# Placement of the state-space output-map computation in the vector engine's per-layer schedule

A Trainium2 kernel in raw Bass, reviewed for correctness before it was run.

## The reference

~~~python
import math
import jax, jax.numpy as jnp
from jax import lax
import numpy as np
D_MODEL = 1024
BATCH = 1
SEQ = 256
DEPTH = 2
HEAD_DIM = 64
D_MIX = D_MODEL
SSM_WIDTH = D_MIX // 4
SSM_CH = 16
SSM_GROUPS = SSM_WIDTH // SSM_CH
SSM_STATE = 64
ATTN_HEADS = (D_MIX - SSM_WIDTH) // (2 * HEAD_DIM)
MLA_HEADS = ATTN_HEADS
MLA_NOPE = HEAD_DIM
MLA_ROPE = HEAD_DIM // 2
MLA_V = HEAD_DIM
MLA_Q_RANK = 192
MLA_KV_RANK = 128
NSA_HEADS = ATTN_HEADS
NSA_KV_HEADS = 2
NSA_REP = NSA_HEADS // NSA_KV_HEADS
NSA_DIM = HEAD_DIM
CMP_BLOCK = 32
CMP_STRIDE = 16
SEL_BLOCK = 64
SEL_TOPN = 8
WINDOW = 256
REL_BUCKETS = 32
REL_MAX_DIST = 128
XATTN_HEADS = 4
XATTN_DIM = D_MODEL // XATTN_HEADS
MEM_TOKENS = 256
FF_DENSE = 2816
N_EXPERTS = 8
TOP_K = 2
FF_EXPERT = 3584
Q_BLOCK = 128
ROPE_THETA = 10000.0
EPS = 1e-6
NEG_INF = -1e30
FORCE = 1e9
N_DENSE = (DEPTH + 1) // 2
N_MOE = DEPTH // 2
MLA_WIDTH = MLA_HEADS * MLA_V
NSA_WIDTH = NSA_HEADS * NSA_DIM
IN_SPLITS = (SSM_WIDTH, MLA_Q_RANK, MLA_KV_RANK, MLA_ROPE, NSA_HEADS * NSA_DIM,
             6 * NSA_KV_HEADS * NSA_DIM, 3 * NSA_HEADS)
IN_COLS = sum(IN_SPLITS)
kernel_name = "hymba_s5_mla_nsa_moe_trunk"
def rmsnorm(x, g):
    xf = x.astype(jnp.float32)
    y = xf * lax.rsqrt(jnp.mean(xf * xf, axis=-1, keepdims=True) + EPS)
    return (y * g.astype(jnp.float32)).astype(x.dtype)
def softmax32(s):
    return jax.nn.softmax(s.astype(jnp.float32), axis=-1)
def t5_bucket(dist):
    n = jnp.maximum(dist, 0)
    exact = REL_BUCKETS // 2
    nf = jnp.maximum(n, exact).astype(jnp.float32)
    large = exact + (jnp.log(nf / exact) / math.log(REL_MAX_DIST / exact)
                     * (REL_BUCKETS - exact)).astype(jnp.int32)
    return jnp.where(n < exact, n, jnp.minimum(large, REL_BUCKETS - 1))
def rope_tables(seq, dim):
    pos = jnp.arange(seq, dtype=jnp.float32)
    inv = 1.0 / (ROPE_THETA ** (jnp.arange(0, dim, 2, dtype=jnp.float32) / dim))
    ang = pos[:, None] * inv[None, :]
    return jnp.cos(ang), jnp.sin(ang)
def apply_rope(x, cos, sin):
    half = x.shape[-1] // 2
    xf = x.astype(jnp.float32)
    x1, x2 = xf[..., :half], xf[..., half:]
    return jnp.concatenate([x1 * cos - x2 * sin, x2 * cos + x1 * sin], axis=-1).astype(x.dtype)
def _cplx_combine(e1, e2):
    a1r, a1i, b1r, b1i = e1
    a2r, a2i, b2r, b2i = e2
    ar = a2r * a1r - a2i * a1i
    ai = a2r * a1i + a2i * a1r
    br = a2r * b1r - a2i * b1i + b2r
    bi = a2r * b1i + a2i * b1r + b2i
    return (ar, ai, br, bi)
def ssm_mixer(u, a_re, a_im, b_re, b_im, c_re, c_im, d, log_dt, w_glu):
    f32 = jnp.float32
    bsz, seq, _ = u.shape
    ug = u.astype(f32).reshape(bsz, seq, SSM_GROUPS, SSM_CH)
    dt = jnp.exp(log_dt.astype(f32))[:, None]
    lr, li = a_re.astype(f32), a_im.astype(f32)
    mag = jnp.exp(lr * dt)
    ab_r, ab_i = mag * jnp.cos(li * dt), mag * jnp.sin(li * dt)
    den = lr * lr + li * li
    nr = ab_r - 1.0
    f_r = (nr * lr + ab_i * li) / den
    f_i = (ab_i * lr - nr * li) / den
    br, bi = b_re.astype(f32), b_im.astype(f32)
    bb_r = f_r[..., None] * br - f_i[..., None] * bi
    bb_i = f_r[..., None] * bi + f_i[..., None] * br
    bu_r = jnp.einsum('bsgc,gpc->bsgp', ug, bb_r)
    bu_i = jnp.einsum('bsgc,gpc->bsgp', ug, bb_i)
    a_r = jnp.broadcast_to(ab_r, bu_r.shape)
    a_i = jnp.broadcast_to(ab_i, bu_r.shape)
    _, _, h_r, h_i = lax.associative_scan(_cplx_combine, (a_r, a_i, bu_r, bu_i), axis=1)
    y = (jnp.einsum('bsgp,gcp->bsgc', h_r, c_re.astype(f32))
         - jnp.einsum('bsgp,gcp->bsgc', h_i, c_im.astype(f32))
         + d.astype(f32).reshape(SSM_GROUPS, SSM_CH) * ug)
    y = jax.nn.gelu(y.reshape(bsz, seq, SSM_WIDTH)).astype(u.dtype)
    return y * jax.nn.sigmoid(y @ w_glu)
def mla_mixer(cq, ckv, kr, q_norm, w_uq, kv_norm, w_ukv, cos, sin):
    bsz, seq, _ = cq.shape
    q = (rmsnorm(cq, q_norm) @ w_uq).reshape(bsz, seq, MLA_HEADS, MLA_NOPE + MLA_ROPE)
    q_nope = q[..., :MLA_NOPE]
    q_rope = apply_rope(q[..., MLA_NOPE:], cos[:, None, :], sin[:, None, :])
    kv = (rmsnorm(ckv, kv_norm) @ w_ukv).reshape(bsz, seq, MLA_HEADS, MLA_NOPE + MLA_V)
    k_nope, v = kv[..., :MLA_NOPE], kv[..., MLA_NOPE:]
    k_rope = apply_rope(kr, cos, sin)
    scale = (MLA_NOPE + MLA_ROPE) ** -0.5
    kpos = jnp.arange(seq)
    def block(i):
        qs = i * Q_BLOCK
        qn = lax.dynamic_slice_in_dim(q_nope, qs, Q_BLOCK, axis=1)
        qr = lax.dynamic_slice_in_dim(q_rope, qs, Q_BLOCK, axis=1)
        s = (jnp.einsum('bqhd,bkhd->bhqk', qn, k_nope)
             + jnp.einsum('bqhr,bkr->bhqk', qr, k_rope)).astype(jnp.float32) * scale
        t = qs + jnp.arange(Q_BLOCK)
        s = jnp.where(kpos[None, :] <= t[:, None], s, NEG_INF)
        p = softmax32(s).astype(v.dtype)
        return jnp.einsum('bhqk,bkhd->bqhd', p, v)
    o = lax.map(block, jnp.arange(seq // Q_BLOCK))
    return o.transpose(1, 0, 2, 3, 4).reshape(bsz, seq, MLA_WIDTH)
def nsa_compress(k, pe, w1, w2):
    bsz, seq, g, dh = k.shape
    ratio = CMP_BLOCK // CMP_STRIDE
    n_chunk = seq // CMP_STRIDE
    nbc = n_chunk - ratio + 1
    ch = k.reshape(bsz, n_chunk, CMP_STRIDE, g, dh)
    blocks = jnp.concatenate([ch[:, j:j + nbc] for j in range(ratio)], axis=2)
    blocks = blocks + pe[None, None, :, None, :]
    flat = blocks.transpose(0, 1, 3, 2, 4).reshape(bsz, nbc, g, CMP_BLOCK * dh)
    return jax.nn.gelu(flat @ w1) @ w2
def nsa_mixer(q, kv, gate_logits, cmp_pe, cmp_w1, cmp_w2, rel_bias):
    f32 = jnp.float32
    bsz, seq, _ = q.shape
    G, R, dh = NSA_KV_HEADS, NSA_REP, NSA_DIM
    dt = q.dtype
    q = q.reshape(bsz, seq, G, R, dh)
    kv = kv.reshape(bsz, seq, 6, G, dh)
    k_cr, v_cr, k_sl, v_sl, k_wn, v_wn = [kv[:, :, j] for j in range(6)]
    gates = jax.nn.sigmoid(gate_logits.astype(f32)).reshape(bsz, seq, 3, G, R).astype(dt)
    k_c = nsa_compress(k_cr, cmp_pe[0], cmp_w1[0], cmp_w2[0])
    v_c = nsa_compress(v_cr, cmp_pe[1], cmp_w1[1], cmp_w2[1])
    nbc = k_c.shape[1]
    nbs = seq // SEL_BLOCK
    n_sel = min(SEL_TOPN, nbs)
    c_end = jnp.arange(nbc) * CMP_STRIDE + CMP_BLOCK - 1
    ci = jnp.arange(nbc)[:, None]
    sj = jnp.arange(nbs)[None, :]
    overlap = ((ci * CMP_STRIDE <= sj * SEL_BLOCK + SEL_BLOCK - 1)
               & (ci * CMP_STRIDE + CMP_BLOCK - 1 >= sj * SEL_BLOCK)).astype(f32)
    k_sb = k_sl.reshape(bsz, nbs, SEL_BLOCK, G, dh).transpose(0, 3, 1, 2, 4)
    v_sb = v_sl.reshape(bsz, nbs, SEL_BLOCK, G, dh).transpose(0, 3, 1, 2, 4)
    pad = ((0, 0), (WINDOW, 0), (0, 0), (0, 0))
    k_wp = jnp.pad(k_wn, pad)
    v_wp = jnp.pad(v_wn, pad)
    rb_h = rel_bias.astype(f32)
    rb_grn = rb_h.reshape(REL_BUCKETS, G, R).transpose(1, 2, 0)
    b_ix = jnp.arange(bsz)[:, None, None, None]
    g_ix = jnp.arange(G)[None, :, None, None]
    gi5 = jnp.arange(G)[None, :, None, None, None]
    ri5 = jnp.arange(R)[None, None, :, None, None]
    scale = dh ** -0.5
    span = Q_BLOCK + WINDOW
    def head_bias(dist):
        return rb_h[t5_bucket(dist)].reshape(*dist.shape, G, R).transpose(2, 3, 0, 1)
    def block(i):
        qs = i * Q_BLOCK
        t = qs + jnp.arange(Q_BLOCK)
        qb = lax.dynamic_slice_in_dim(q, qs, Q_BLOCK, axis=1)
        gb = lax.dynamic_slice_in_dim(gates, qs, Q_BLOCK, axis=1)
        dist_c = t[:, None] - c_end[None, :]
        ok_c = dist_c >= 0
        s_c = jnp.einsum('bqgrd,bngd->bgrqn', qb, k_c).astype(f32) * scale + head_bias(dist_c)
        p_c = softmax32(jnp.where(ok_c, s_c, NEG_INF)) * ok_c.any(-1)[:, None].astype(f32)
        o_c = jnp.einsum('bgrqn,bngd->bqgrd', p_c.astype(dt), v_c)
        imp = jnp.einsum('bgrqn,nm->bgqm', p_c, overlap)
        cur = t // SEL_BLOCK
        forced = (sj == 0) | (sj == cur[:, None]) | (sj == cur[:, None] - 1)
        future = sj * SEL_BLOCK > t[:, None]
        imp = jnp.where(forced, FORCE, jnp.where(future, -FORCE, imp))
        _, idx = lax.top_k(imp, n_sel)
        k_g = k_sb[b_ix, g_ix, idx].reshape(bsz, G, Q_BLOCK, n_sel * SEL_BLOCK, dh)
        v_g = v_sb[b_ix, g_ix, idx].reshape(bsz, G, Q_BLOCK, n_sel * SEL_BLOCK, dh)
        kpos = (idx[..., None] * SEL_BLOCK + jnp.arange(SEL_BLOCK)).reshape(bsz, G, Q_BLOCK, n_sel * SEL_BLOCK)
        dist_s = t[:, None] - kpos
        bias_s = rb_grn[gi5, ri5, t5_bucket(dist_s)[:, :, None]]
        s_s = jnp.einsum('bqgrd,bgqmd->bgrqm', qb, k_g).astype(f32) * scale + bias_s
        p_s = softmax32(jnp.where((dist_s >= 0)[:, :, None], s_s, NEG_INF))
        o_s = jnp.einsum('bgrqm,bgqmd->bqgrd', p_s.astype(dt), v_g)
        k_w = lax.dynamic_slice_in_dim(k_wp, qs, span, axis=1)
        v_w = lax.dynamic_slice_in_dim(v_wp, qs, span, axis=1)
        kpos_w = qs - WINDOW + jnp.arange(span)
        dist_w = t[:, None] - kpos_w[None, :]
        ok_w = (dist_w >= 0) & (dist_w < WINDOW) & (kpos_w >= 0)[None, :]
        s_w = jnp.einsum('bqgrd,blgd->bgrql', qb, k_w).astype(f32) * scale + head_bias(dist_w)
        p_w = softmax32(jnp.where(ok_w, s_w, NEG_INF))
        o_w = jnp.einsum('bgrql,blgd->bqgrd', p_w.astype(dt), v_w)
        o = (gb[:, :, 0][..., None] * o_c + gb[:, :, 1][..., None] * o_s
             + gb[:, :, 2][..., None] * o_w)
        return o.reshape(bsz, Q_BLOCK, G * R * dh)
    o = lax.map(block, jnp.arange(seq // Q_BLOCK))
    return o.transpose(1, 0, 2, 3).reshape(bsz, seq, NSA_WIDTH)
def cross_attn(h, mem, g_x, g_mem, wq, wkv, wo):
    bsz, seq, _ = h.shape
    m = mem.shape[1]
    q = (rmsnorm(h, g_x) @ wq).reshape(bsz, seq, XATTN_HEADS, XATTN_DIM)
    kv = (rmsnorm(mem, g_mem) @ wkv).reshape(bsz, m, 2, XATTN_HEADS, XATTN_DIM)
    k, v = kv[:, :, 0], kv[:, :, 1]
    s = jnp.einsum('bshd,bmhd->bhsm', q, k).astype(jnp.float32) * XATTN_DIM ** -0.5
    p = softmax32(s).astype(v.dtype)
    o = jnp.einsum('bhsm,bmhd->bshd', p, v).reshape(bsz, seq, XATTN_HEADS * XATTN_DIM)
    return o @ wo
def swiglu(x, wg, wu, wd):
    return (jax.nn.silu(x @ wg) * (x @ wu)) @ wd
def moe_swiglu(x, router, wg, wu, wd):
    bsz, seq, d = x.shape
    xt = x.reshape(-1, d)
    logits = (xt @ router).astype(jnp.float32)
    top_v, top_i = lax.top_k(logits, TOP_K)
    w = jax.nn.softmax(top_v, axis=-1)
    comb = jnp.sum(jax.nn.one_hot(top_i, N_EXPERTS, dtype=jnp.float32) * w[..., None], axis=1)
    comb = comb.astype(xt.dtype)
    out = jnp.zeros_like(xt)
    for e in range(N_EXPERTS):
        out = out + comb[:, e:e + 1] * swiglu(xt, wg[e], wu[e], wd[e])
    return out.reshape(bsz, seq, d)
def setup_inputs(seed: int = 0) -> dict:
    key = jax.random.key(seed)
    ks = iter(jax.random.split(key, 48))
    f32 = jnp.float32
    L, G, P, C = DEPTH, SSM_GROUPS, SSM_STATE, SSM_CH
    def nrm(shape, scale):
        return jax.random.normal(next(ks), shape, f32) * scale
    def gain(shape):
        return 1.0 + nrm(shape, 0.02)
    return {
        "x": nrm((BATCH, SEQ, D_MODEL), 1.0),
        "mem": nrm((BATCH, MEM_TOKENS, D_MODEL), 1.0),
        "w_in": nrm((L, D_MODEL, IN_COLS), D_MODEL ** -0.5),
        "w_out": nrm((L, D_MIX, D_MODEL), D_MIX ** -0.5),
        "mix_norm": gain((L, D_MODEL)),
        "out_norm": gain((L, D_MIX)),
        "ssm_a_re": -0.5 + nrm((L, G, P), 0.01),
        "ssm_a_im": jnp.pi * jnp.arange(P, dtype=f32) + nrm((L, G, P), 0.01),
        "ssm_b_re": nrm((L, G, P, C), C ** -0.5),
        "ssm_b_im": nrm((L, G, P, C), C ** -0.5),
        "ssm_c_re": nrm((L, G, C, P), P ** -0.5),
        "ssm_c_im": nrm((L, G, C, P), P ** -0.5),
        "ssm_d": nrm((L, SSM_WIDTH), 1.0),
        "ssm_log_dt": jax.random.uniform(next(ks), (L, G), f32, math.log(1e-3), math.log(1e-1)),
        "ssm_w_glu": nrm((L, SSM_WIDTH, SSM_WIDTH), SSM_WIDTH ** -0.5),
        "mla_q_norm": gain((L, MLA_Q_RANK)),
        "mla_w_uq": nrm((L, MLA_Q_RANK, MLA_HEADS * (MLA_NOPE + MLA_ROPE)), MLA_Q_RANK ** -0.5),
        "mla_kv_norm": gain((L, MLA_KV_RANK)),
        "mla_w_ukv": nrm((L, MLA_KV_RANK, MLA_HEADS * (MLA_NOPE + MLA_V)), MLA_KV_RANK ** -0.5),
        "nsa_cmp_pe": nrm((L, 2, CMP_BLOCK, NSA_DIM), 0.1),
        "nsa_cmp_w1": nrm((L, 2, CMP_BLOCK * NSA_DIM, NSA_DIM), (CMP_BLOCK * NSA_DIM) ** -0.5),
        "nsa_cmp_w2": nrm((L, 2, NSA_DIM, NSA_DIM), NSA_DIM ** -0.5),
        "rel_bias": nrm((REL_BUCKETS, NSA_HEADS), 0.5),
        "xattn_norm": gain((L, D_MODEL)),
        "mem_norm": gain((L, D_MODEL)),
        "xattn_wq": nrm((L, D_MODEL, XATTN_HEADS * XATTN_DIM), D_MODEL ** -0.5),
        "xattn_wkv": nrm((L, D_MODEL, 2 * XATTN_HEADS * XATTN_DIM), D_MODEL ** -0.5),
        "xattn_wo": nrm((L, XATTN_HEADS * XATTN_DIM, D_MODEL), D_MODEL ** -0.5),
        "ffn_norm": gain((L, D_MODEL)),
        "dense_w_gate": nrm((N_DENSE, D_MODEL, FF_DENSE), D_MODEL ** -0.5),
        "dense_w_up": nrm((N_DENSE, D_MODEL, FF_DENSE), D_MODEL ** -0.5),
        "dense_w_down": nrm((N_DENSE, FF_DENSE, D_MODEL), FF_DENSE ** -0.5),
        "moe_router": nrm((N_MOE, D_MODEL, N_EXPERTS), D_MODEL ** -0.5),
        "moe_w_gate": nrm((N_MOE, N_EXPERTS, D_MODEL, FF_EXPERT), D_MODEL ** -0.5),
        "moe_w_up": nrm((N_MOE, N_EXPERTS, D_MODEL, FF_EXPERT), D_MODEL ** -0.5),
        "moe_w_down": nrm((N_MOE, N_EXPERTS, FF_EXPERT, D_MODEL), FF_EXPERT ** -0.5),
        "final_norm": gain((D_MODEL,)),
    }
def reference(x, mem, w_in, w_out, mix_norm, out_norm, ssm_a_re, ssm_a_im, ssm_b_re, ssm_b_im,
              ssm_c_re, ssm_c_im, ssm_d, ssm_log_dt, ssm_w_glu, mla_q_norm, mla_w_uq, mla_kv_norm,
              mla_w_ukv, nsa_cmp_pe, nsa_cmp_w1, nsa_cmp_w2, rel_bias, xattn_norm, mem_norm, xattn_wq,
              xattn_wkv, xattn_wo, ffn_norm, dense_w_gate, dense_w_up, dense_w_down, moe_router,
              moe_w_gate, moe_w_up, moe_w_down, final_norm):
    seq = x.shape[1]
    cos, sin = rope_tables(seq, MLA_ROPE)
    offsets = np.cumsum(IN_SPLITS)[:-1].tolist()
    o1 = SSM_WIDTH
    o2 = SSM_WIDTH + MLA_WIDTH
    h = x
    for l in range(DEPTH):
        proj = rmsnorm(h, mix_norm[l]) @ w_in[l]
        u, cq, ckv, kr, nq, nkv, ngate = jnp.split(proj, offsets, axis=-1)
        y_ssm = ssm_mixer(u, ssm_a_re[l], ssm_a_im[l], ssm_b_re[l], ssm_b_im[l], ssm_c_re[l],
                          ssm_c_im[l], ssm_d[l], ssm_log_dt[l], ssm_w_glu[l])
        y_mla = mla_mixer(cq, ckv, kr, mla_q_norm[l], mla_w_uq[l], mla_kv_norm[l], mla_w_ukv[l], cos, sin)
        y_nsa = nsa_mixer(nq, nkv, ngate, nsa_cmp_pe[l], nsa_cmp_w1[l], nsa_cmp_w2[l], rel_bias)
        g = out_norm[l]
        y = jnp.concatenate([rmsnorm(y_ssm, g[:o1]), rmsnorm(y_mla, g[o1:o2]),
                             rmsnorm(y_nsa, g[o2:])], axis=-1)
        h = h + y @ w_out[l]
        h = h + cross_attn(h, mem, xattn_norm[l], mem_norm[l], xattn_wq[l], xattn_wkv[l], xattn_wo[l])
        hn = rmsnorm(h, ffn_norm[l])
        if l % 2 == 0:
            h = h + swiglu(hn, dense_w_gate[l // 2], dense_w_up[l // 2], dense_w_down[l // 2])
        else:
            h = h + moe_swiglu(hn, moe_router[l // 2], moe_w_gate[l // 2], moe_w_up[l // 2],
                               moe_w_down[l // 2])
    return rmsnorm(h, final_norm)
_drawn_inputs = setup_inputs
def setup_inputs(seed=0):
    import zlib
    import numpy as np
    out = dict(_drawn_inputs(seed))
    spreads = {}
    factors = {'ssm_a_re': 23.238,
     'mla_q_norm': 3.098,
     'xattn_norm': 8.0,
     'mem_norm': 8.0,
     'final_norm': 7.202,
     'ffn_norm': 3.914}
    for name, (base, spread) in spreads.items():
        noise = np.random.default_rng([zlib.crc32(name.encode()), seed]).standard_normal(out[name].shape)
        drawn = base * np.exp(spread * noise) if base else spread * noise
        out[name] = __import__('jax').numpy.asarray(drawn.astype(out[name].dtype))
    for name, factor in factors.items():
        out[name] = (out[name] * factor).astype(out[name].dtype)
    return out
~~~

## The kernel before

This version passed the check below.

Parts that the change does not touch are left out, as marked.

~~~python
import math
from contextlib import ExitStack
import concourse.bass as bass
from concourse import mybir
import numpy as np
ALU = mybir.AluOpType
ACT = mybir.ActivationFunctionType
AX = mybir.AxisListType
F32 = mybir.dt.float32
F32R = mybir.dt.float32r
U32 = mybir.dt.uint32
I32 = mybir.dt.int32
P = 128
D = 1024
KD = D // P
T = 256
TT = T // P
L = 2
NH = 6
HD = 64
NOPE, ROPE = 64, 32
QK = NOPE + ROPE
NCMP = 15
CSTRIDE = 16
NPAIR = 16
XH = 4
FD, FE = 2816, 3584
NE = 8
PIECE = 256
DENSE_PIECES, MOE_PIECES = FD // PIECE, FE // PIECE
EPS = 1e-6
NEG = -1e30
BUCKETS, MAX_DIST = 32, 128
RING = 6
SLOT = 2048
COMMON = 27
DENSE_CHUNKS = 3 * DENSE_PIECES
MOE_CHUNKS = 3 * MOE_PIECES
LAYER_CHUNKS = COMMON + DENSE_CHUNKS
assert LAYER_CHUNKS % RING == 0 and MOE_CHUNKS % RING == 0
CHUNKS = LAYER_CHUNKS + COMMON + NE * MOE_CHUNKS
MOE_FIRST = LAYER_CHUNKS + COMMON
LP = {}
# ... lines 44 to 48 left out
LPW = _at
C_MIX, C_OUT, C_XN, C_MEM, C_FFN = 0, 8, 16, 24, 32
C_ARE, C_AIM, C_LDT, C_D, C_KVN, C_QN, C_PE = 40, 48, 56, 64, 66, 67, 69
assert C_PE + 2 * NPAIR == LP["cols"][1]
CS = {}
# ... lines 54 to 58 left out
CSW = _at
ROT = 5
JOBS = []
COLUMN_BANKS = {"hT0": 5, "hT1": 6, "hT2": 7, "hT3": 4}
# ... lines 63 to 76 left out
HEADS = 18
LEAD = 3
MEM_FIRST, MEM_VALUES = 7, 11
MEMK = {2: 0, 6: 1, 10: 2, 14: 3}
STATES = {1: 3, 3: 4, 5: 5, 7: 6, 9: 7}
STATES_OUT = {1: (0, 1), 4: (2, 3), 8: (4, 5), 13: (6, 7)}
PAIR_ORDER = (0, 3, 1, 4, 2, 5)
# ... lines 84 to 131 left out
NAMES = [j[0] for j in JOBS]
assert len(set(NAMES)) == len(NAMES)
DRAINS = {e: [j[0] for j in JOBS if j[1] == e] for e in ("act", "dve")}
PLAIN = [j[0] for j in JOBS if j[2] is None]
INDEX_STEPS = 18
SUM_ORDER = (2, 0, 3, 1)
MOE_COUNTS = {"onehot": 2, "gathered": NE, "xe": NE, "oh_t": 1, "oh": 1, "silu": NE * MOE_PIECES, "hid": NE * MOE_PIECES,
# ... lines 139 to 149 left out
def trunk(nc, x, firsts, mem, weights, lparams, consts, onehot, relb, fgain, out, scratch, biasline, routed, expert_out, mem_cols):
    with ExitStack() as ctx:
        place = {}
        def sb(name, shape, dt=F32):
            place[name] = (nc.sbuf_base + 31) // 32 * 32
            return ctx.enter_context(nc.sbuf_tensor(name, shape, dt))
        def over(name, shape, of, at=0):
            return nc.alloc_sbuf_tensor_at(name, shape, F32R, offset=place[of] + 4 * at)
        def sem(name):
            return ctx.enter_context(nc.semaphore(name))
# ... lines 160 to 248 left out
        HALF = SLOT // 2
# ... lines 250 to 285 left out
        banks = [ctx.enter_context(nc.psum_tensor(f"bank{i}", [P, 512], F32)) for i in range(8)]
# ... lines 287 to 546 left out
        N = MOE_PIECES
# ... lines 548 to 1482 left out
        def _(act):
            A = act.activation
# ... lines 1485 to 1759 left out
        def _(dve):
# ... lines 1761 to 1766 left out
                ins.then_inc(dve_drained[l], 1)
            def settled(name):
                dve.wait_ge(dve_drained[l], DRAINS["dve"].index(name) + 1)
            def tt(out, a, b, op):
                return dve.tensor_tensor(out, a, b, op)
            def squares(src, junk, to):
                return dve.tensor_tensor_reduce(junk, src, src, 1.0, 0.0, ALU.mult, ALU.add, to)
            def mean_eps(a, n, width):
                return dve.tensor_scalar(ss[:, a:a + n], ss[:, a:a + n], 1.0 / width, EPS, ALU.mult, ALU.add)
            def transposes_lower(stage, to, gain, n, tiles=range(4), up=colr):
                for i in tiles:
                    dve.wait_ge(tr_upper[l], n + i + 1)
                    for k in range(2):
                        kk = 2 * i + k
                        ins = dve.scalar_tensor_tensor(to[:, kk, :], bank(f"{stage}T{i}")[:, k * T:(k + 1) * T],
                                                       cols[:, gain + kk:gain + kk + 1], f32(up[:, kk, :]),
                                                       ALU.mult, ALU.subtract)
                    drained(ins)
            for ap, v in ((ql[64:128, 1, :], 0.0), (hid[:, :], 0.0), (kcT[:, :, :], 0.0), (pc[:, :, :, :], 0.0),
                          (xc[:, :, :, :], NEG)):
                dve.memset(ap, v)
            q = [par[:, i, :] for i in range(16)]
            dt_, x1, th, kk, red, ab, mag, sn, cn, abr, abi, den, nr, fr, fi, tmp = q
            lr, li = cols[:, C_ARE:C_ARE + 8], cols[:, C_AIM:C_AIM + 8]
            def angles(l):
                dve.wait_ge(trig_ready[l], 1)
                tt(x1, lr, dt_, ALU.mult).then_inc(par_ready[l], 1)
                link(tt(th, li, dt_, ALU.mult))
                magic = 12582912.0
                link(dve.tensor_scalar(kk, th, 1.0 / (2 * math.pi), magic, ALU.mult, ALU.add))
                link(dve.tensor_scalar(kk, kk, -magic, None, ALU.add))
                c1 = 6.28125
                c2 = float(np.float32(np.round((2 * math.pi - c1) * 2 ** 20) / 2 ** 20))
                c3 = 2 * math.pi - c1 - c2
                link(dve.scalar_tensor_tensor(red, kk, -c1, th, ALU.mult, ALU.add))
                link(dve.scalar_tensor_tensor(red, kk, -c2, red, ALU.mult, ALU.add))
                link(dve.scalar_tensor_tensor(red, kk, -c3, red, ALU.mult, ALU.add))
                link(dve.tensor_scalar(red, red, 3.1415925, -3.1415925, ALU.min, ALU.max))
                link(dve.tensor_scalar(ab, red, -1.0, None, ALU.mult))
                link(tt(ab, ab, red, ALU.min))
                dve.tensor_scalar(ab, ab, 1.0, math.pi / 2, ALU.mult, ALU.add).then_inc(par_ready[l], 1)
            def input_factors(l):
                tt(den, lr, lr, ALU.mult)
                link(tt(tmp, li, li, ALU.mult))
                link(tt(den, den, tmp, ALU.add))
                link(dve.reciprocal(den, den))
                dve.wait_ge(trig_ready[l], 4)
                tt(abr, mag, cn, ALU.mult)
                link(tt(abi, mag, sn, ALU.mult))
                link(dve.tensor_scalar(nr, abr, -1.0, None, ALU.add))
                tt(fr, nr, lr, ALU.mult)
                link(tt(tmp, abi, li, ALU.mult))
                link(tt(fr, fr, tmp, ALU.add))
                link(tt(fr, fr, den, ALU.mult))
                tt(fi, abi, lr, ALU.mult)
                link(tt(tmp, nr, li, ALU.mult))
                link(tt(fi, fi, tmp, ALU.subtract))
                link(tt(fi, fi, den, ALU.mult))
            def x_lower(half):
                for k in range(4 * half, 4 * half + 4):
                    if k % 2 == 0:
                        dve.wait_ge(tr_upper[0], k // 2 + 1)
                    ins = dve.scalar_tensor_tensor(coll[:, k, :], opening_x[half][:, k % 4, :], cols[:, C_MIX + k:C_MIX + k + 1],
                                                   f32(colr[:, k, :]), ALU.mult, ALU.subtract)
                    if k % 2:
                        ins.then_inc(dve_drained[0], 1)
            def first_chunk_lower(half):
                dve.wait_ge(wt_upper[0] if half else first_upper, 1)
                xw = slice(half * HALF, (half + 1) * HALF)
                dve.tensor_tensor(lower[:, 0, xw], opening_w[half], f32(coluf[:, xw]),
                                  ALU.subtract).then_inc(wt_split[0] if half else first_split, 1)
            angles(0)
            for l in range(L):
                xh = columns[l]
                if l:
                    transposes_lower("h", coll, C_MIX, 0, up=xh)
                else:
                    x_lower(0)
                    dve.wait_ge(bias_landed, 32)
                    dve.tensor_scalar(pt[0:33, 1, 0:NH], pt[0:33, 1, 0:NH], 8.0, None, ALU.mult).then_inc(p_dve, 1)
                    first_chunk_lower(0)
                    x_lower(1)
                    first_chunk_lower(1)
                    dve.wait_ge(p_pe, 1)
                    dve.tensor_copy(biasrow, banks[3][0:NH, 0:384]).then_inc(p_dve, 1)
                layer_chunk_lower(dve, l, 1)
                dve.wait_ge(squared[l], 1)
                mean_eps(0, 2, D).then_inc(ss_ready[l], 1)
                input_factors(l)
                dve.wait_ge(rstd_ready[l], 1)
                dve.tensor_scalar(rstd_half, rstd[:, 0:2], 0.5, None, ALU.mult)
                if l == 0:
                    dve.wait_ge(cst_landed, 16)
                for t in range(TT):
                    ins = dve.tensor_scalar(pt[:, 0, t * P:(t + 1) * P], ident, rstd[:, t:t + 1], None, ALU.mult)
                ins.then_inc(diagonal_ready[l], 1)
                layer_chunk_lower(dve, l, 2)
                dve.wait_ge(rows_spread[l], 1)
                spread = dve.tensor_copy(rows_bc[:, :], banks[5][:, 0:T])
                if l == 0:
                    spread.then_inc(rows_read, 1)
                    dve.wait_ge(rows_read, 1)
                else:
                    link(spread)
                wait_tile(dve, l, "u")
                if l == 0:
                    tt(uT[:, 0, :], banks[0][:, 0:T], rows_bc[:, :], ALU.mult)
                    drained(tt(uT[:, 1, :], banks[7][:, 0:T], rows_bc[:, :], ALU.mult))
                else:
                    drained(tt(uT[:, :, :], bank("u")[:, :].rearrange("p (c n) -> p c n", c=2),
                               rows_bc[:, :].unsqueeze(1).broadcast_to([P, 2, T]), ALU.mult))
                layer_chunk_lower(dve, l, 3)
                dve.memset(krp[:, :, 0:64], 0.0)
                link(dve.memset(kc[:, :, 2, :], 0.0))
                dve.tensor_copy(kc[:, :, 2, 0:32:2], cols[:, C_PE:C_PE + 32].rearrange("p (v m) -> p v m", v=2))
                layer_chunk_lower(dve, l, 4)
                wait_drained(dve, l, "zB")
                link(dve.tensor_scalar(gates, gates, 1.0, 0.5, ALU.add, ALU.mult))
                def rotate(out, x1, x2, c, s):
                    if len(x1.shape) == 3:
                        a, b = (rt[:, i, 0:TT * 16].rearrange("p (t n) -> p t n", t=TT) for i in range(2))
                    else:
                        a, b = (rt[:, i, :].rearrange("p (t h n) -> p t h n", t=TT, h=NH) for i in range(2))
                    tt(a, x1, c, ALU.mult)
                    link(tt(b, x2, s, ALU.mult))
                    link(tt(out[0], a, b, ALU.subtract))
                    tt(a, x2, c, ALU.mult)
                    link(tt(b, x1, s, ALU.mult))
                    return tt(out[1], a, b, ALU.add)
                rotate((krp[:, :, 64:80], krp[:, :, 80:96]), z[:, :, 320:336], z[:, :, 336:352], cos2, sin2).then_inc(rope_ready[l], 1)
                layer_chunk_lower(dve, l, 5)
                wait_tile(dve, l, "q0")
                b = bank("q0")[:, :].rearrange("p (m n) -> p m n", m=2)
                r = rows_bc[:, :].unsqueeze(1).broadcast_to([P, 2, T])
                drained(tt(qz[:, 0:2, :], b, r, ALU.mult))
                layer_chunk_lower(dve, l, 6)
                wait_tile(dve, l, "q1")
                tt(qz[:, 2, :], bank("q1")[:, 0:256], rows_bc[:, :], ALU.mult)
                drained(tt(kslT[:, :], bank("q1")[:, 256:512], rows_bc[:, :], ALU.mult))
                for v, name in enumerate(("ck", "cv")):
                    wait_tile(dve, l, name)
                    for gi in range(2):
                        x = slice(gi * 64, (gi + 1) * 64)
                        b = bank(name)[x, 0:T]
                        tt(kc[0:64, v, gi, :], b, rows_bc[x, :], ALU.mult)
                        ins = tt(kc[64:128, v, gi, 0:255], b[:, 1:256], rows_bc[x, 1:256], ALU.mult)
                    drained(ins)
                dve.wait_ge(lp_landed, 16)
                def output_maps():
                    frb, fib = (f.unsqueeze(2).broadcast_to([P, 8, 32]) for f in (fr, fi))
                    t0 = pt[:, 0, 0:256].rearrange("p (j n) -> p j n", j=8)
                    t1 = pt[:, 1, 0:256].rearrange("p (j n) -> p j n", j=8)
                    tt(cp[:, 0], ct[:, 0], frb, ALU.mult)
                    tt(t0, ct[:, 1], fib, ALU.mult)
                    tt(cp[:, 1], ct[:, 0], fib, ALU.mult)
                    link(tt(t1, ct[:, 1], frb, ALU.mult))
                    tt(cp[:, 0], cp[:, 0], t0, ALU.subtract)
                    dve.scalar_tensor_tensor(cp[:, 1], cp[:, 1], -1.0, t1, ALU.mult, ALU.subtract).then_inc(ct_ready[l], 1)
                def states(j):
                    wait_tile(dve, l, f"bu{j}")
                    if j == 0:
                        dve.wait_ge(ftab_ready[l], l + 1)
                    b = bank(f"bu{j}")[:, :].rearrange("p (c n) -> p c n", c=2)
                    f0, f1 = (ftab[l][c][:, j, :].unsqueeze(1).broadcast_to([P, 2, T]) for c in range(2))
                    if j >= 4:
                        dve.wait_ge(g_free[l], j - 3)
                    gg = state[j % 4]
                    tt(tmpd[:, 0:2, :], b, f0, ALU.mult)
                    drained(tt(tmpd[:, 2:4, :], b, f1, ALU.mult))
                    settled(f"bu{j}")
                    tt(gg[:, 0, :], tmpd[:, 0, :], tmpd[:, 3, :], ALU.add)
                    link(tt(gg[:, 1, :], tmpd[:, 1, :], tmpd[:, 2, :], ALU.subtract))
                    for c in range(2):
                        ins = dve.tensor_tensor_scan(gg[:, c, :], mag[:, j:j + 1].broadcast_to([P, T]), gg[:, c, :], 0.0,
                                                     ALU.mult, ALU.add)
                    ins.then_inc(scan_ready[l], 1)
                def memory_lower():
                    dve.wait_ge(mem_back if l else mem_kept, 16)
                    for k in range(KD):
                        dve.wait_ge(mem_upper[l], k + 1)
                        dve.scalar_tensor_tensor(memr[:, k, :], memraw[:, k, :], cols[:, C_MEM + k:C_MEM + k + 1],
                                                 f32(xh[:, k, :]), ALU.mult, ALU.subtract).then_inc(mem_split[l], 1)
                wait_tile(dve, l, "hid")
                b = bank("hid")
                link(dve.tensor_copy(rt[:, 0, 0:1], b[:, 30:31]))
                drained(dve.tensor_scalar(hid[:, :].rearrange("p (g n) -> p g n", g=2)[:, :, 0:NCMP],
                                          b[:, 0:30].rearrange("p (g n) -> p g n", g=2), rt[:, 0, 0:1], None, ALU.add))
                settled("hid")
                wait_tile(dve, l, "qr")
                b = bank("qr")[:, 0:384].rearrange("p (t h n) -> p t h n", t=TT, h=NH)
                c, s = (x.unsqueeze(2).broadcast_to([P, TT, NH, 16]) for x in (cos2, sin2))
                drained(rotate((qrow[:, :, :, 64:80], qrow[:, :, :, 80:96]), b[:, :, :, 0:16], b[:, :, :, 16:32], c, s))
                states(0)
                states(1)
                wait_tile(dve, l, "kcv")
                b = bank("kcv")
                dve.tensor_copy(kcT[0:64, 0, :], b[0:64, 0:16])
                dve.tensor_copy(kcT[64:128, 1, :], b[64:128, 0:16])
                drained(tt(vbd[:, :].rearrange("p (h n) -> p h n", h=NH), b[0:96, 16:80].unsqueeze(1).broadcast_to([96, NH, 64]),
                           cs("vcm")[0:96, :].unsqueeze(2).broadcast_to([96, NH, 64]), ALU.mult))
                output_maps()
                states(2)
                def masked_scores(i):
                    wait_tile(dve, l, f"s{i}")
                    if i >= 4:
                        wait_tile(dve, l, f"pT{i - 4}")
                    b, p = bank(f"s{i}"), prob[:, i % 4, :]
                    a = 2 * head_of(i)
                    m = cmask if i < NH else btab[:, head_of(i) % NH, :]
                    sc = -float(QK) ** -0.5 if i < NH else -float(HD) ** -0.5
                    dve.tensor_tensor_reduce(p[:, 0:128], b[:, 0:128], m[:, 128:256], sc, 3.0e38, ALU.add, ALU.min,
                                             mx[:, a:a + 1])
                    drained(dve.tensor_tensor_reduce(p[:, 128:384], b[:, 128:384], m, sc, 3.0e38, ALU.add, ALU.min,
                                                     mx[:, a + 1:a + 2]))
                dve.wait_ge(bias_back, 16)
                wait_tile(dve, l, "sc")
                b = bank("sc")[:, 0:192].rearrange("p (t h n) -> p t h n", t=2, h=NH)
                tt(xc[:, 0, :, 0:7], b[:, 0, :, 0:7], btab[:, :, 159:256:CSTRIDE], ALU.add)
                ins = tt(xc[:, 1, :, 0:NCMP], b[:, 1, :, 0:NCMP], btab[:, :, 31:256:CSTRIDE], ALU.add)
                drained(ins)
                settled("sc")
                cmx3 = cmx.rearrange("p (t h) -> p t h", t=2)
                csum3 = csum.rearrange("p (t h) -> p t h", t=2)
                link(dve.tensor_reduce(cmx3, xc[:, :, :, 0:NCMP], AX.X, ALU.max))
                tt(pc[:, :, :, 0:NCMP], xc[:, :, :, 0:NCMP], cmx3.unsqueeze(3).broadcast_to([P, TT, NH, NCMP]),
                   ALU.subtract).then_inc(cmp_ready[l], 1)
                masked_scores(0)
                dve.wait_ge(cexp_ready[l], 1)
                link(dve.tensor_reduce(csum3, pc[:, :, :, 0:NCMP], AX.X, ALU.add))
                link(dve.reciprocal(csum, csum))
                link(tt(csum3, csum3, gates[:, :, 0:NH], ALU.mult))
                link(tt(csum3, csum3, cs("okc").unsqueeze(2).broadcast_to([P, TT, NH]), ALU.mult))
                masked_scores(1)
                masked_scores(2)
                wait_tile(dve, l, "qT2")
                for t in range(TT):
                    wait_tile(dve, l, f"oc{t}")
                    drained(tt(row[:, t, 640:1024].rearrange("p (h n) -> p h n", h=NH),
                               bank(f"oc{t}")[:, 0:384].rearrange("p (h n) -> p h n", h=NH),
                               csum3[:, t, :].unsqueeze(2).broadcast_to([P, NH, 64]), ALU.mult))
                def group_outputs(n):
                    dve.wait_ge(prob_ready[l], NH * (n + 1))
                    s3 = sums[:, 12 * n:12 * n + 12].rearrange("p (h t) -> p t h", t=2)
                    r3 = rinv[:, 12 * n:12 * n + 12].rearrange("p (t h) -> p t h", t=2)
                    link(dve.reciprocal(r3, s3))
                    if n:
                        link(tt(r3, r3, gates[:, :, n * NH:(n + 1) * NH], ALU.mult))
                    dve.wait_ge(pe_note[l], NH * (n + 1))
                    for t in range(TT):
                        o = ob[t][:, 0:384].rearrange("p (h n) -> p h n", h=NH)
                        w = r3[:, t, :].unsqueeze(2).broadcast_to([P, NH, 64])
                        a = (256, 640, 640)[n]
                        to = row[:, t, a:a + 384]
                        if n == 0:
                            tt(to.rearrange("p (h n) -> p h n", h=NH), o, w, ALU.mult).then_inc(o_read[l], 1)
                        else:
                            x = tmpdf[:, t * 512:t * 512 + 384]
                            tt(x.rearrange("p (h n) -> p h n", h=NH), o, w, ALU.mult).then_inc(o_read[l], 1)
                            dve.wait_ge(o_read[l], TT * n + t + 1)
                            link(tt(to, to, x, ALU.add))
                for i in range(HEADS):
                    for n in scored_at(i):
                        masked_scores(n)
                    if i == 0:
                        memory_lower()
                        layer_chunk_lower(dve, l, MEM_FIRST)
                    if i in MEMK:
                        layer_chunk_lower(dve, l, MEM_FIRST + MEMK[i] + 1)
                    if i in STATES:
                        states(STATES[i])
                    if i == HEADS - LEAD - 1:
                        dve.wait_ge(g_free[l], 8)
                        for c in range(2):
                            dve.scalar_tensor_tensor(uT[:, c, :], uT[:, c, :], cols[:, C_D + c:C_D + c + 1], yb[:, c * T:(c + 1) * T],
                                                     ALU.mult, ALU.add).then_inc(ys_pre[l], 1)
                    if i in (NH, 2 * NH):
                        group_outputs(i // NH - 1)
                layer_chunk_lower(dve, l, MEM_VALUES + 1)
                group_outputs(2)
                wait_tile(dve, l, "yr")
                wait_drained(dve, l, "gl")
                y3 = row[:, :, 0:256]
                drained(dve.scalar_tensor_tensor(y3, pt[:, 0, :].rearrange("p (t n) -> p t n", t=2), 1.0, bank("yr")[:, :].rearrange("p (t n) -> p t n", t=2),
                                                 ALU.add, ALU.mult))
                settled("yr")
                link(dve.tensor_scalar(y3, y3, 0.5, None, ALU.mult))
                for s, (a, n) in enumerate(((0, 256), (256, 384), (640, 384))):
                    for t in range(TT):
                        ins = squares(row[:, t, a:a + n], w1f[:, t * D + a:t * D + a + n], ss[:, 2 * s + t:2 * s + t + 1])
                link(ins)
                mean_eps(0, 2, 256)
                mean_eps(2, 4, 384).then_inc(ss_ready[l], 1)
                layer_chunk_lower(dve, l, MEM_VALUES + 2)
                dve.wait_ge(rstd_ready[l], 3)
                for s, (a, n) in enumerate(((0, 256), (256, 384), (640, 384))):
                    ins = dve.tensor_scalar(row[:, 1, a:a + n], row[:, 1, a:a + n], rstd[:, 2 * s + 1:2 * s + 2], None, ALU.mult)
                ins.then_inc(row_ready[l], 1)
                layer_chunk_lower(dve, l, MEM_VALUES + 3)
                layer_chunk_lower(dve, l, 15)
                def add_half(stage, n, t):
                    wait_tile(dve, l, f"{stage}{n}_{t}")
                    hs = h[:, t, n * 512:(n + 1) * 512]
                    drained(tt(hs, hs, bank(f"{stage}{n}_{t}")[:, :], ALU.add))
                def half_squares(stage, n, t):
                    settled(f"{stage}{n}_{t}")
                    hs = h[:, t, n * 512:(n + 1) * 512]
                    return squares(hs, w1f[:, t * D + n * 512:t * D + (n + 1) * 512], ssh[:, 2 * n + t:2 * n + t + 1])
                def row_mean():
                    link(tt(ss[:, 0:2], ssh[:, 0:2], ssh[:, 2:4], ALU.add))
                    mean_eps(0, 2, D).then_inc(ss_ready[l], 1)
                transposes_lower("y", xor, C_OUT, 4, (0, 1))
                layer_chunk_lower(dve, l, 16)
                transposes_lower("y", xor, C_OUT, 4, (2, 3))
                layer_chunk_lower(dve, l, 17)
                for t in range(TT):
                    add_half("wo", 0, t)
                for t in range(TT):
                    half_squares("wo", 0, t)
                layer_chunk_lower(dve, l, 18)
                transposes_lower("x", xor, C_XN, 8, (0, 1))
                add_half("wo", 1, 0)
                layer_chunk_lower(dve, l, 19)
                add_half("wo", 1, 1)
                half_squares("wo", 1, 0)
                transposes_lower("x", xor, C_XN, 8, (2, 3))
                link(half_squares("wo", 1, 1))
                row_mean()
                layer_chunk_lower(dve, l, 20)
                dve.wait_ge(rstd_ready[l], 4)
                link(dve.tensor_scalar(xsc, rstd[:, 0:2], 0.0625, None, ALU.mult))
                layer_chunk_lower(dve, l, 21)
                def memory_max(i):
                    wait_tile(dve, l, f"xs{i}")
                    link(dve.tensor_reduce(xmx[:, 2 * i:2 * i + 2], bank(f"xs{i}")[:, :].rearrange("p (t n) -> p t n", t=2),
                                           AX.X, ALU.max))
                    dve.scalar_tensor_tensor(xnm[:, 2 * i:2 * i + 2], xmx[:, 2 * i:2 * i + 2], -1.0, xsc,
                                             ALU.mult, ALU.mult).then_inc(xmax_ready[l], 1)
                def over_sums(i):
                    wait_drained(dve, l, f"xs{i}")
                    link(dve.reciprocal(xri[:, 2 * i:2 * i + 2], xsum[:, 2 * i:2 * i + 2]))
                    for t in range(TT):
                        p = xprob[:, i % 3, t * T:(t + 1) * T]
                        ins = dve.tensor_scalar(p, p, xri[:, 2 * i + t:2 * i + t + 1], None, ALU.mult)
                    ins.then_inc(xprob_ready[l], 1)
                def probabilities_drain(i):
                    wait_tile(dve, l, f"xp{i}")
                    if i >= 2:
                        wait_tile(dve, l, f"xo{i - 2}")
                    drained(dve.tensor_copy(pt[:, i % 2, :], bank(f"xp{i}")[:, :]))
                memory_max(0)
                layer_chunk_lower(dve, l, 22)
                over_sums(0)
                memory_max(1)
                layer_chunk_lower(dve, l, 23)
                probabilities_drain(0)
                over_sums(1)
                memory_max(2)
                probabilities_drain(1)
                over_sums(2)
                memory_max(3)
                over_sums(3)
                for i in range(XH):
                    if 0 < i < XH - 1:
                        probabilities_drain(i + 1)
                    if i == 2:
                        layer_chunk_lower(dve, l, 24)
                    dve.wait_ge(tr_upper[l], 12 + i + 1)
                    drained(dve.tensor_tensor(colr[:, 2 * i:2 * i + 2, :].rearrange("p k n -> p (k n)"), bank(f"xo{i}")[:, :],
                                              f32(xor[:, 2 * i:2 * i + 2, :]).rearrange("p k n -> p (k n)"), ALU.subtract))
                layer_chunk_lower(dve, l, 25)
                for t in range(TT):
                    add_half("xw", 0, t)
                for t in range(TT):
                    half_squares("xw", 0, t)
                layer_chunk_lower(dve, l, 26)
                def feature_columns(tiles):
                    if l == 0:
                        transposes_lower("f", coll, C_FFN, 16, tiles, colu)
                        return
                    for i in tiles:
                        wait_tile(dve, l, f"fT{i}")
                        for k in range(2):
                            kk = 2 * i + k
                            ins = dve.tensor_scalar(col[:, kk, :], bank(f"fT{i}")[:, k * T:(k + 1) * T],
                                                    cols[:, C_FFN + kk:C_FFN + kk + 1], None, ALU.mult)
                        drained(ins)
                def last_half(low):
                    feature_columns((0, 1))
                    add_half("xw", 1, 0)
                    half_squares("xw", 1, 0)
                    add_half("xw", 1, 1)
                    low(1)
                    feature_columns((2, 3))
                    link(half_squares("xw", 1, 1))
                    row_mean()
                choose, differences, shares = router_on_dve(dve)
                def last_half_and_choose():
                    last_half(lambda c: None)
                    choose()
                if l == 0:
                    dense_dve(dve, last_half, lambda: angles(1))
                else:
                    moe_dve(dve, moe[0], 0, MOE_FIRST, last_half_and_choose, differences, shares)
            def finish(m):
                last_rows_dve(dve, m)
                dve.wait_ge(fg_landed, 16)
                dve.wait_ge(m["added"], m.at("added", 4))
                tt(row[:, 1, 0:512], h[:, 1, 0:512], fg[:, 0:512], ALU.mult)
                dve.wait_ge(f_act, 4)
                link(tt(ss[:, 0:2], ssh[:, 0:4:2], ssh[:, 1:4:2], ALU.add))
                mean_eps(0, 2, D).then_inc(f_dve, 1)
                tt(row[:, 1, 512:1024], h[:, 1, 512:1024], fg[:, 512:1024], ALU.mult).then_inc(f_weighted, 1)
                dve.wait_ge(f_pool, 1)
                dve.scalar_tensor_tensor(row[:, 0, :], h[:, 0, :], rstd[:, 0:1], fg, ALU.mult, ALU.mult).then_inc(scaled_first, 1)
            dve.wait_ge(flag_ready, 1)
            v = dve.value_load(flag[0:1, 0:1], min_val=0, max_val=1)
            at_flag = seq[0]
            with dve.If(v == 0):
                finish(moe[0])
            seq[0] = at_flag
            with dve.Else():
                last_rows_dve(dve, moe[0])
                dve.wait_ge(moe[0]["added"], 4)
                dve.sem_inc(flag_again, 1)
                moe_dve(dve, moe[1], 1, CHUNKS, *[lambda: None] * 3)
                finish(moe[1])
        @block.gpsimd
        def _(pool):
            seq = [0]
            def link(ins):
                seq[0] += 1
                ins.then_inc(pool_seq, 1)
                pool.wait_ge(pool_seq, seq[0])
            def tt(out, a, b, op):
                return pool.tensor_tensor(out, a, b, op)
            def mean_eps(a, n, width):
                return pool.tensor_scalar(ss[:, a:a + n], ss[:, a:a + n], 1.0 / width, EPS, ALU.mult, ALU.add)
            def power(a, n, counter):
                tt(rstd[:, a:a + n], ss[:, a:a + n], half[:, 0:1].broadcast_to([P, n]), ALU.pow).then_inc(counter, 1)
            table = {}
            def tables(l, re, im, other):
                table.update(re=re, im=im, other=other)
                pool.wait_ge(trig_ready[l], 4)
                pool.tensor_copy(re[:, :, 0:1], par[:, 8, :].unsqueeze(2))
                link(pool.tensor_copy(im[:, :, 0:1], par[:, 7, :].unsqueeze(2)))
            def double(m, between=lambda: None):
                re, im = table["re"], table["im"]
                a, b = (f[:, :, m - 1:m].broadcast_to([P, 8, m]) for f in (re, im))
                x = gf[:, 0:8 * m].rearrange("p (j n) -> p j n", j=8)
                y = table["other"][:, 0:8 * m].rearrange("p (j n) -> p j n", j=8)
                tt(re[:, :, m:2 * m], re[:, :, 0:m], a, ALU.mult)
                tt(x, im[:, :, 0:m], b, ALU.mult)
                tt(im[:, :, m:2 * m], re[:, :, 0:m], b, ALU.mult)
                link(tt(y, im[:, :, 0:m], a, ALU.mult))
                between()
                tt(re[:, :, m:2 * m], re[:, :, m:2 * m], x, ALU.subtract)
                return tt(im[:, :, m:2 * m], im[:, :, m:2 * m], y, ALU.add)
            for l in range(L):
                if l == 0:
                    tables(0, *ftab[0], btabf[:, 0:1024])
                    for m in (1, 2, 4):
                        link(double(m))
                if l == 0:
                    pool.wait_ge(cst_landed, 32)
                pool.wait_ge(ss_ready[l], 1)
# ... lines 2232 to 2440 left out
def kernel(**inputs):
# ... lines 2442 to 2458 left out
    t = {k: nc.dram_tensor(f"in_{k}", v.shape, F32, kind="ExternalInput").ap() for k, v in arrays.items()}
    out = nc.dram_tensor("out_0", (T, D), F32, kind="ExternalOutput").ap()
    scratch = nc.dram_tensor("skewed_bias", (NH, P, 384), F32, kind="Internal").ap()
    biasline = nc.dram_tensor("bias_rows", (NH, 384), F32, kind="Internal").ap()
    routed = nc.dram_tensor("routed_rows", ((NE + 4) * P, D), F32, kind="Internal").ap()
    mem_cols = nc.dram_tensor("memory_columns", (P, KD * T), F32, kind="Internal").ap()
    expert_out = nc.dram_tensor("expert_rows", ((NE - 1) * P + 1, D), F32, kind="Internal").ap()
# ... lines 2466 to 2469 left out
~~~

## The change

The vector engine folds the discretisation factors `fr` and `fi` into the state-space output matrices and announces them with `ct_ready[l]`. The change moves this call, `output_maps()`, from just before `states(2)` to the first trip of the head loop. The third state, the compressed attention and the first masked scores then start earlier, and the maps are still made ahead of the first state outputs, which `STATES_OUT` places at step 1.

~~~diff
--- before.py
+++ after.py
@@ -1963,9 +1963,8 @@
                 dve.tensor_copy(kcT[0:64, 0, :], b[0:64, 0:16])
                 dve.tensor_copy(kcT[64:128, 1, :], b[64:128, 0:16])
                 drained(tt(vbd[:, :].rearrange("p (h n) -> p h n", h=NH), b[0:96, 16:80].unsqueeze(1).broadcast_to([96, NH, 64]),
                            cs("vcm")[0:96, :].unsqueeze(2).broadcast_to([96, NH, 64]), ALU.mult))
-                output_maps()
                 states(2)
                 def masked_scores(i):
                     wait_tile(dve, l, f"s{i}")
                     if i >= 4:
@@ -2027,8 +2026,9 @@
                 for i in range(HEADS):
                     for n in scored_at(i):
                         masked_scores(n)
                     if i == 0:
+                        output_maps()
                         memory_lower()
                         layer_chunk_lower(dve, l, MEM_FIRST)
                     if i in MEMK:
                         layer_chunk_lower(dve, l, MEM_FIRST + MEMK[i] + 1)
~~~

## The check

The check is the build for the chip, then a run in the instruction-level simulator with its race detector on. The run must end, and the outputs must be finite and agree with the reference within bounds. The ways it can end:

A. it passes
B. a data race: two accesses to the same memory (SBUF, PSUM or DRAM) that nothing orders, a PSUM bank conflict among them
C. a semaphore race: a wait that different increments can meet, or an increment or clear that is not ordered with a wait and can change what the wait sees
D. deadlock or hang: instructions wait on each other for ever, whether the build finds the cycle, the simulator stops, or the run times out
E. NaN or inf turns up in an output or on the way
F. wrong values: finite, but they differ from the reference by more than the check allows
G. a read of memory that was never written or still holds another tile's data, or an access out of bounds
H. the build refuses the kernel: no space, an operand or instruction that the hardware rules do not allow, or a check of the builder such as low-precision accumulation
I. the chip stops the program with an error

## The review, before the run

The arithmetic is unchanged; what moves is when `output_maps()` touches its buffers and when `ct_ready[l]` rises. The list of buffers is `ct`, `fr`, `fi`, `cp`, and the two scratch views `pt[:, 0, 0:256]` and `pt[:, 1, 0:256]`.

**Scratch in `pt` (least trusted).** `t0` and `t1` are slices of `pt`. The other visible uses of `pt` are:
- bias staging before the layer's work;
- the diagonal of `rstd`;
- the gate value read beside `bank("yr")`;
- the transposed cross-attention probabilities, `dve.tensor_copy(pt[:, i % 2, :], bank(f"xp{i}")[:, :])`.

So `pt` is a two-deep ring for transposed probabilities, lent out as scratch when attention is idle. The 18 self-attention heads also have transposes, the `pT{i}` tiles. DVE never drains one in the head loop, and DMA and GpSimd cannot read PSUM, so ScalarE must drain them. The natural target is `pt[:, i % 2, 0:384]`. The Act block is left out, so this is inferred.

Before the change, `output_maps()` preceded `masked_scores(0)` in DVE order. The Act drain of `pT0` needs PE's transpose, which needs head 0's exponentials, which need the drained increment of `masked_scores(0)`. That chain put every Act drain of a head into `pt` after the last DVE read of `t0` and `t1`.

After the change, DVE has already issued `masked_scores(0)`, `(1)`, `(2)` and those of `scored_at(0)` when it writes `t0`. Head 0 can then be exponentiated, transposed and copied to `pt[:, 0]` with no wait on DVE's scratch use, and head 1 likewise to `pt[:, 1]`. The columns overlap: 0:256 against 0:384.

`output_maps()` gained no wait. Its only semaphore operations are the internal `link` and the final `ct_ready`. `wait_tile(dve, l, f"pT{i - 4}")` concerns PE's transpose and the `prob` ring, not the consumer of `pt`. The Trainium skill's big-picture page says engines run in parallel and are ordered only by semaphores, so DVE program order does not hold Act back. PE's read of `pt` for the head's output matmul is exposed in the same way. Without a detector, the damage would be finite wrong probabilities or wrong `cp`.

**Deadlock through `ct_ready`.** It still rises once per layer. Before reaching it, DVE now also passes the waits for `sc`, `cexp_ready`, `qT2`, `oc0`, `oc1` and the early scores. A consumer that waited for `ct_ready` ahead of producing one of these would close a cycle. `STATES_OUT` first uses states 0 and 1 at step 1, after those tiles, so a PE wait placed there is satisfiable. The PE code is left out, so some risk remains.

**`fr`, `fi`.** They are written by `input_factors(l)` on DVE. No visible code rewrites them before `angles(1)` and the next `input_factors`, which come after the head loop. Safe.

**`ct`.** In layer 0 it is guarded by `dve.wait_ge(lp_landed, 16)`, still earlier in the stream. A reload for the next layer that is tied to `ct_ready` only moves later.

**`cp`.** Layer 1 rewrites it long after layer 0's state outputs, which end before the `yr` stage. Safe.

**Function scope.** `output_maps` is defined in the same layer body before the loop, and `if i == 0` runs it exactly once per layer. Increment counts are unchanged, and `link` counts sequentially, so its targets move with the call.

**States ring.** `states(2)` uses `tmpd` and `state[2]`, not `pt` or `cp`. Moving it earlier is harmless, and `g_free` is needed only from `j >= 4`.

**Shapes and rules.** Both scratch slices are [P, 8, 32], fully written before they are read. No new operand forms appear, so a build refusal or NaN is unlikely.

The doubt that no visible line closes is the scratch in `pt` against the self-attention drains.

A 0.13, B 0.67, C 0.01, D 0.10, E 0.01, F 0.06, G 0.01, H 0.01, I 0.00

Forecast: B

## The result

The version failed with a data race.

~~~text
RaceCondition: Single-core race (core 0)
WRITE(pt) without proper synchronization with prior op WRITE(pt) which is DVE instruction #134, but this WRITE is only synchronized with DVE instructions through #126.
Prior Instruction I-9598 : DVE TensorTensor out=[dt.float32@pt_set:[[1024, 128], [1, 256]]] in=[dt.float32@lp_set+6949:[[7205, 128], [1, 256]], dt.float32@small_set+360:[[512, 128], [1, 8], [0, 32]]] op=AluOpType.mult 
Current Instruction I-7050 : ACT Activation wait:S[mm_done_0]>=32 out=[dt.float32@pt_set:[[1024, 128], [1, 384]]] in=[dt.float32@bank4_set:[[512, 128], [1, 384]], 0, 1, 0] func=ActivationFunctionType.Copy  update:S[act_drained_0]++1
~~~

## The repair

A later version passed the same check. Against the failing version:

~~~diff
--- before.py
+++ after.py
@@ -1908,20 +1908,20 @@
                     for gi in range(2):
                         x = slice(gi * 64, (gi + 1) * 64)
                         b = bank(name)[x, 0:T]
                         tt(kc[0:64, v, gi, :], b, rows_bc[x, :], ALU.mult)
                         ins = tt(kc[64:128, v, gi, 0:255], b[:, 1:256], rows_bc[x, 1:256], ALU.mult)
                     drained(ins)
                 dve.wait_ge(lp_landed, 16)
                 def output_maps():
                     frb, fib = (f.unsqueeze(2).broadcast_to([P, 8, 32]) for f in (fr, fi))
-                    t0 = pt[:, 0, 0:256].rearrange("p (j n) -> p j n", j=8)
-                    t1 = pt[:, 1, 0:256].rearrange("p (j n) -> p j n", j=8)
+                    t0 = tmpdf[:, 0:256].rearrange("p (j n) -> p j n", j=8)
+                    t1 = tmpdf[:, 256:512].rearrange("p (j n) -> p j n", j=8)
                     tt(cp[:, 0], ct[:, 0], frb, ALU.mult)
                     tt(t0, ct[:, 1], fib, ALU.mult)
                     tt(cp[:, 1], ct[:, 0], fib, ALU.mult)
                     link(tt(t1, ct[:, 1], frb, ALU.mult))
                     tt(cp[:, 0], cp[:, 0], t0, ALU.subtract)
                     dve.scalar_tensor_tensor(cp[:, 1], cp[:, 1], -1.0, t1, ALU.mult, ALU.subtract).then_inc(ct_ready[l], 1)
                 def states(j):
                     wait_tile(dve, l, f"bu{j}")
                     if j == 0:
@@ -2022,18 +2022,19 @@
                             x = tmpdf[:, t * 512:t * 512 + 384]
                             tt(x.rearrange("p (h n) -> p h n", h=NH), o, w, ALU.mult).then_inc(o_read[l], 1)
                             dve.wait_ge(o_read[l], TT * n + t + 1)
                             link(tt(to, to, x, ALU.add))
                 for i in range(HEADS):
                     for n in scored_at(i):
                         masked_scores(n)
                     if i == 0:
                         output_maps()
+                        dve.wait_ge(ct_ready[l], 1)
                         memory_lower()
                         layer_chunk_lower(dve, l, MEM_FIRST)
                     if i in MEMK:
                         layer_chunk_lower(dve, l, MEM_FIRST + MEMK[i] + 1)
                     if i in STATES:
                         states(STATES[i])
                     if i == HEADS - LEAD - 1:
                         dve.wait_ge(g_free[l], 8)
                         for c in range(2):
~~~

## Which parts matter

Each of these was run through the same check:

- only the part of the repair at lines 1917 to 1918 (from `t0 = pt[:, 0, 0:256].rearrange("p (j n) -> p j n", j=8)`) of the failing version: failed with a data race ("RaceCondition: Single-core race (core 0) / WRITE(lp) without proper synchronization with prior op READ(lp) which is DVE instruction #137, but this WRITE is only synchronized with DVE instructions through #136. / Prior Instruction I-9602 : DVE TensorTensor wait:S[dve_seq]>=38 out=[dt.float32@cp_set:[[512, 128], [1, 256]]] in=[dt.float32@cp_set:[[512, 128], [1, 256]], dt.float32@lp_set+2533:[[7205, 128], [1, 256]]] op=AluOpType.subtract ")
- only the part of the repair at lines 2031 to 2031 (from `memory_lower()`) of the failing version: failed with a data race, as before

## Why

The fault is a scratch buffer whose loan ran out. In the failing version `output_maps()` writes `t0 = pt[:, 0, 0:256]` and `t1 = pt[:, 1, 0:256]`. The change moves the call from before `states(2)`, ahead of all masked scores, to trip 0 of the head loop.

In the old place, the order came from code position. DVE issued `output_maps()` first and only later `masked_scores(0)`. Act cannot drain a head's transposed probabilities until PE has transposed them. That needs the exponentials, which need the increment in `drained(...)` that closes `masked_scores`. So waiting for a score also covered DVE's earlier use of `pt`. The Act and PE lines are left out; this chain is inferred, and the passing run agrees with it.

In the new place, `masked_scores(0)`, `(1)` and `(2)`, and those of `scored_at(0)`, come before `output_maps()` in DVE order. An Act copy released by one of them knows nothing of the scratch writes, and `output_maps()` itself waits for nothing on Act.

The message fits this:
- The prior write is a DVE multiply into `pt_set` at offset 0, 256 columns, from `lp_set+6949` and a broadcast operand. That is `tt(t0, ct[:, 1], fib, ALU.mult)`, the second instruction of `output_maps()`. It is DVE #134, so the call begins at #133.
- The current write is an ACT Copy of 384 columns from bank 4 into the same offset. The only wait printed on it is `S[mm_done_0]>=32`, by its name a count of finished matmuls.
- The tool counts this write as ordered with DVE only up to #126, which lies before #133.

Columns 0:256 lie inside 0:384, so the two writes collide. Which head's tile this Act copy drains, and which DVE line #126 is, depends on left-out lines.

The repair has two parts, and both were needed.

Moving the scratch to `tmpdf[:, 0:256]` and `tmpdf[:, 256:512]` removes the collision with Act. This is a cure: DVE no longer writes `pt` here. The wait alone, with the scratch still in `pt`, failed as before. That is expected, since a wait by DVE on its own `ct_ready` does not hold Act back.

The move alone exposed a second race. The printed prior read is #137, the subtract into `cp[:, 0]`, which reads `t0` at `lp_set+2533`; so `tmpdf` lies in the memory the tool calls `lp`. The later write is ordered only through #136. That instruction is the `link(tt(t1, ...))`, whose `dve_seq` count #137 waits for. The later write was not ordered after the two instructions that follow it, which read `t0` and `t1`.

The added `dve.wait_ge(ct_ready[l], 1)` closes this, because `ct_ready[l]` is incremented by the last instruction of `output_maps()`.

The partial run's output, as printed, does not name the later writer. Its ordering through #136 suggests DVE itself. The first multiply of `states(3)`, called at trip 1 through `STATES`, writes `tmpd[:, 0:2, :]` and would fit if `tmpdf` is the flat view of `tmpd`. A write in `memory_lower()` is not excluded.

For that second race it is not settled whether the wait cures a hazard of the chip or only meets the checker's rule for one engine. Putting `output_maps()` back before `states(2)` also restores order: the version before the change passed that way.

## On a chip

Yes, it could do harm: Act might overwrite `t0` or `t1` before DVE has read them, giving a wrong `cp`, or DVE might overwrite transposed probabilities that PE still has to read, giving finite wrong values according to timing. This rests on the code and on the Trainium skill's big-picture page, which says that engines run in parallel and that unsynchronised access to the same memory is a real hazard; no chip run is shown.

## The review in hindsight

The review was right in both cause and letter. The deciding step was to ask what had ordered the scratch in `pt` before the move. It found that the order was only the position ahead of `masked_scores(0)`, then wrote that "DVE has already issued `masked_scores(0)`, `(1)`, `(2)` and those of `scored_at(0)` when it writes `t0`".

It also worked out the other party without seeing the Act block. DVE never drains a `pT{i}` tile in the head loop, and DMA and GpSimd cannot read PSUM, so ScalarE must. It guessed the target `pt[:, i % 2, 0:384]` and the overlap "0:256 against 0:384". The message shows an ACT Copy of 384 columns at offset 0 of `pt_set`.

It marked the Act copy as inferred, which was proper. It also listed PE's read of `pt` as exposed; the message reports only the two writes, so that part stays untested.

## What to carry to other kernels

When a block of code is moved past the instruction that releases another engine, list every scratch buffer the block borrows and find what ordered it before. If the answer is only "it came earlier in this engine's stream", the move removes that order, even though no line of the block changed.
When the scratch is moved to another buffer, check that buffer's next writer too, on the same engine as well: here the new place raced until DVE waited for the block's last instruction.
